# A change to a kernel

A Trainium2 kernel in raw Bass. Each change is traced through the code before it is run; then its result is given, and at the end why.

## The inputs

From the reference program:

~~~python
D_MODEL = 2048
BATCH = 1
SEQ = 128
DEPTH = 2
DEC_BATCH = 1
DEC_SEQ = 128
PAST_LEN = 128
GRID_W = 64
HEAD_DIM = 128
N_HEADS_A = D_MODEL // (2 * HEAD_DIM)
N_HEADS_B = D_MODEL // (2 * HEAD_DIM)
N_KV_B = max(1, N_HEADS_B // 4)
G_B = N_HEADS_B // N_KV_B
NA_ROWS = 8
NA_COLS = 16
WIN_B = 128
BLK = 128
D_RNN = D_MODEL
N_RG_BLOCKS = 16
RG_BLOCK = D_RNN // N_RG_BLOCKS
CONV_W = 4
CONV_PAD_L = 2
RG_C = 8.0
D_FF = 4 * D_MODEL
ROPE_BASE = 10000.0
EPS = 1e-6
NEG = -1e30
N_ATT_LAYERS = (DEPTH + 1) // 2
N_REC_LAYERS = DEPTH // 2
QA_W = N_HEADS_A * HEAD_DIM
QB_W = N_HEADS_B * HEAD_DIM
KVB_W = N_KV_B * HEAD_DIM
D_ATT_IN = 3 * QA_W + QB_W + 2 * KVB_W
D_ATT_OUT = QA_W + QB_W
kernel_name = "hybrid_diffusion_na_swa_rglru_step"
~~~

The reference program's inputs, by name, type and shape:

~~~text
x_prompt: float32 [1, 128, 2048]
x_sample: float32 [1, 128, 2048]
c: float32 [1, 2048]
cache_a_k: float32 [1, 1, 128, 8, 128]
cache_a_v: float32 [1, 1, 128, 8, 128]
cache_b_k: float32 [1, 1, 128, 2, 128]
cache_b_v: float32 [1, 1, 128, 2, 128]
state_rg_fwd: float32 [1, 1, 2048]
state_rg_bwd: float32 [1, 1, 2048]
c_ctx: float32 [2048]
w_ada: float32 [2, 2048, 12288]
b_ada: float32 [2, 12288]
g_pre_mix: float32 [2, 2048]
g_post_mix: float32 [2, 2048]
g_pre_ffn: float32 [2, 2048]
g_post_ffn: float32 [2, 2048]
w_att_in: float32 [1, 2048, 4608]
w_att_out: float32 [1, 2048, 2048]
sink_b: float32 [1, 2, 4]
rpb_a: float32 [1, 8, 15, 31]
w_rec_in: float32 [1, 2048, 4096]
conv_w: float32 [1, 4, 2048]
conv_b: float32 [1, 2048]
w_rg_a: float32 [1, 2, 16, 128, 128]
b_rg_a: float32 [1, 2, 2048]
w_rg_x: float32 [1, 2, 16, 128, 128]
b_rg_x: float32 [1, 2, 2048]
rg_lambda: float32 [1, 2, 2048]
w_rec_out: float32 [1, 2048, 2048]
w_ff1: float32 [2, 2048, 8192]
w_ff2: float32 [2, 8192, 2048]
~~~

## The kernel

This version passes the check below. Parts that the changes do not touch are left out, as marked.

~~~python
import concourse.bass as bass
from concourse import mybir
from contextlib import ExitStack
D = 2048
T = 128
NG = 2
P = 128
KC = D // P
FF = 4 * D
HD = 128
NA = 8
NKV = 2
QKV_W = 3 * NA * HD + NA * HD + 2 * NKV * HD
QA0, KA0, VA0, QB0, KB0, VB0 = 0, 1024, 2048, 3072, 4096, 4352
GRID_W = 64
RPB_ROWS, RPB_COLS = 15, 31
EPS = 1e-6
SCALE = float(HD) ** -0.5
BLK = 512
QKV_BLOCKS = QKV_W // BLK
TILE = 4
NRAW = 4
NSPLIT = 4
GELU_C = 0.7978845608028654
class Sweep:
    def __init__(self, name, n, mode, weight, col0, tiles, blocks, ada, ada_at, order, out, skew=True):
        self.name, self.n, self.mode = name, n, mode
        self.weight, self.col0 = weight, col0
        self.tiles, self.blocks = tiles, blocks
        self.ada, self.ada_at = ada, ada_at
        self.order = order
        self.out = out
        self.skew = skew
        self.halves = 2 * order.count("M")
        assert order.count("M") == tiles * blocks and len(order) % NRAW == 0
def plan(w):
    ma = "MA" * 4
    sweeps = [
        Sweep("ada0", 8, None, None, 0, 0, 0, "cols", (0, 0), "AAAA", None),
        Sweep("att_in_a", 4, "token", w["att_in"], 0, 4, 1, "gate", (0, 8), ma, "qkv"),
        Sweep("att_in_b", 5, "token", w["att_in"], 4, 4, 1, "cols", (0, 12), ma, "qkv"),
        Sweep("att_out_a", 3, "token", w["att_out"], 0, 4, 1, "cols", (0, 17), ma, "op"),
        Sweep("att_out_b", 1, "token", w["att_out"], 3, 4, 1, None, None, "MMMM", "op"),
        Sweep("ff1_0", 8, "feature", w["ff1_0"], 0, 4, 2, "cols", (1, 0), "MMA" * 4, "hidden"),
        Sweep("ff2_0", 4, "token", w["ff2_0"], 0, 16, 1, "gate", (0, 20), "MMA" * 4 + "M" * 8, "op", False),
        Sweep("rec_in_a", 4, "feature", w["rec_in"], 0, 4, 1, "gate", (1, 8), ma, "xr"),
        Sweep("rec_in_b", 4, "feature", w["rec_in"], 4, 4, 1, "cols", (1, 12), ma, "gr"),
        Sweep("rec_out", 4, "token", w["rec_out"], 0, 4, 1, "cols", (1, 16), ma, "op"),
        Sweep("ff1_1", 8, "feature", w["ff1_1"], 0, 4, 2, None, None, "M" * 8, "hidden"),
        Sweep("ff2_1", 4, "token", w["ff2_1"], 0, 16, 1, "gate", (1, 20), "MMA" * 4 + "M" * 8, "op", False),
    ]
    pos = half = ada = token = feature = gate = main = 0
    for s in sweeps:
        s.pos0, s.main0, s.half0, s.ada0, s.token0, s.feature0, s.gate0 = pos, main, half, ada, token, feature, gate
        pos += s.n * len(s.order)
        main += s.n * s.order.count("M")
        half += s.n * s.halves
        ada += s.n * bool(s.ada)
        gate += s.n * (s.ada == "gate")
        if s.mode == "token":
            token += s.n * s.blocks
        if s.mode == "feature":
            feature += s.n * s.blocks
    return sweeps
def hybrid_step(nc, A, out):
    fp32 = mybir.dt.float32
    fp32r = mybir.dt.float32r
    ALU = mybir.AluOpType
    ACT = mybir.ActivationFunctionType
    AX = mybir.AxisListType.X
    def tiles_of(w):
        return w.rearrange("(t c p) n -> t p c n", c=TILE, p=P)
    W = {
        "att_in": tiles_of(A["w_att_in"][0]), "att_out": tiles_of(A["w_att_out"][0]),
        "rec_in": tiles_of(A["w_rec_in"][0]), "rec_out": tiles_of(A["w_rec_out"][0]),
        "ff1_0": tiles_of(A["w_ff1"][0]), "ff1_1": tiles_of(A["w_ff1"][1]),
        "ff2_0": tiles_of(A["w_ff2"][0]), "ff2_1": tiles_of(A["w_ff2"][1]),
    }
    W_ada = [tiles_of(A["w_ada"][layer]) for layer in range(2)]
    S = {s.name: s for s in plan(W)}
    sweeps = list(S.values())
    for s in sweeps:
        s.early = {"att_in_a": 2, "att_out_a": 4, "ff1_0": 4, "rec_in_a": 4, "rec_out": 4, "ff1_1": 4}.get(s.name, 0)
    ctx = ExitStack()
    with ctx:
        def sb(name, shape, dt=fp32):
            return ctx.enter_context(nc.sbuf_tensor(name, shape, dt))
        def sem(name):
            return ctx.enter_context(nc.semaphore(name))
# ... lines 90 to 95 left out
        R = sb("R", [P, 16384])
# ... lines 97 to 101 left out
        ident = sb("ident", [P, P])
# ... lines 103 to 128 left out
        gr = R[:, 4096:8192].rearrange("p (c t) -> p c t", t=NG * T)
# ... lines 130 to 132 left out
        decay = R[:, 10240:12288].rearrange("p (c d n) -> p c d n", c=4, d=2)
        drive = R[:, 12288:14336].rearrange("p (c d n) -> p c d n", c=4, d=2)
        root = R[:, 14336:16384].rearrange("p (c d n) -> p c d n", c=4, d=2)
# ... lines 136 to 151 left out
        states = small[:, 96:96 + 2 * KC]
        state_rows = rpb[0:2 * KC, 0, :]
        CONV_W, CONV_B, B_A, B_X, LAM, H0 = 0, 64, 80, 112, 144, 176
        ps = [ctx.enter_context(nc.psum_tensor(f"bank{i}", [P, BLK], fp32)) for i in range(8)]
# ... lines 156 to 214 left out
        heads_ready = sem("heads_ready")
        conv_step = sem("conv_step")
        conv_ready = sem("conv_ready")
        gates_done = sem("gates_done")
        gates_read = sem("gates_read")
        roots_ready = sem("roots_ready")
        rg_step = sem("rg_step")
        scanned = sem("scanned")
        act_step = sem("act_step")
        gelu_square = sem("gelu_square")
        gelu_arg = sem("gelu_arg")
        gelu_tanh = sem("gelu_tanh")
        gelu_ready = sem("gelu_ready")
        y_ready = sem("y_ready")
        y_hi = sem("y_hi")
        y_split = sem("y_split")
        states_turned = sem("states_turned")
        state_rows_ready = sem("state_rows_ready")
        block = ctx.enter_context(nc.Block())
        def first(it):
            return isinstance(it, int) and it == 0
        def stream(s, it, p):
            return p % NRAW, 16 * (s.pos0 // NRAW + it * (len(s.order) // NRAW) + p // NRAW + 1)
        def released(s, it, p):
            if p >= NRAW:
                at, upto = (s, it), p - NRAW + 1
            elif first(it):
                k = sweeps.index(s)
                if k == 0:
                    return None
                b = sweeps[k - 1]
                at, upto = (b, b.n - 1), len(b.order) - NRAW + p + 1
            else:
                at, upto = (s, it - 1), len(s.order) - NRAW + p + 1
            b, i = at
            if b.order[upto - 1] == "M":
                return lo_ready, 2 * (b.main0 + i * b.order.count("M") + b.order[:upto].count("M"))
            return ada_used, TILE * b.ada0 + i * b.order.count("A") + b.order[:upto].count("A")
        def iterations(eng, s, body, before):
            body(s, 0, before)
            if s.n == 2:
                body(s, 1, (s, 0))
            elif s.n > 2:
                with eng.Fori(1, s.n) as it:
                    body(s, it, (s, it - 1))
            return s, s.n - 1
        class Steps:
            def __init__(self, eng, sem):
                self.eng, self.sem, self.n, self.ahead = eng, sem, 0, 0
            def __call__(self, ins):
                self.n += 1
                ins.then_inc(self.sem, 1)
                self.eng.wait_ge(self.sem, self.n + self.ahead)
        @block.sync
        def _(sp):
            def tiles(s, it, before):
                m = a = 0
                for p, kind in enumerate(s.order):
# ... lines 273 to 286 left out
            sp.dma_start(stage[0:96, 0, :], A["vectors"][0:96, :]).then_inc(vec_a_landed, 16)
            sp.dma_start(ident[:, :], A["ident"]).then_inc(id_landed, 16)
            sp.dma_start(sel[:, :], A["sel"]).then_inc(id_landed, 16)
            for s in sweeps:
                iterations(sp, s, tiles, None)
        @block.gpsimd
        def _(pool):
            def ada_loads(s, it, before):
                b = s.ada0 + it
                layer, col = s.ada_at
                if not isinstance(b, int) or b > 0:
                    pool.wait_ge(ada_row, b)
                src = A["b_ada"][layer:layer + 1, bass.ds((col + it) * BLK, BLK)]
                pool.dma_start(bias_rows[0:NG, :], src.broadcast_to([NG, BLK])).then_inc(bias_landed, 16)
                if s.ada == "gate":
                    name = "g_post_ffn" if col >= 20 else "g_post_mix"
                    pool.wait_ge(ada_fin, b)
                    src = A[name][layer:layer + 1, bass.ds(it * BLK, BLK)]
                    pool.dma_start(gain_rows[:, :], src.broadcast_to([P, BLK])).then_inc(gain_landed, 16)
            def rsqrt(n):
                pool.wait_ge(mean_ready, n)
                nc.gpsimd.tensor_tensor(rstd, mean, half_neg, ALU.pow).then_inc(rstd_ready, 1)
# ... lines 309 to 318 left out
            def load_rpb(quad):
                for r in range(2):
                    for rk in range(2):
                        at = 4 * quad * RPB_ROWS * RPB_COLS + (rk - r + 7) * RPB_COLS - 48
                        src = bass.AP(tensor=A["rpb_a"].tensor, offset=at,
                                      ap=[[1, GRID_W], [RPB_ROWS * RPB_COLS, 4], [1, GRID_W]])
                        pool.dma_start(rpb[GRID_W * r:GRID_W * (r + 1), :, GRID_W * rk:GRID_W * (rk + 1)], src)\
                            .then_inc(rpb_landed, 16)
# ... lines 327 to 349 left out
            rsqrt(5)
            iterations(pool, S["rec_in_a"], ada_loads, None)
            def rg_loads(s, it, before):
                for j in range(4):
                    if not (first(it) and j < 2):
                        pool.wait_ge(gates_done, 4 * it + j - 1)
                    for k, name in enumerate(("w_rg_a", "w_rg_x")):
                        src = A[name][0, :, bass.ds(4 * it + j, 1), :, :].rearrange("d o k j -> k d (o j)")
                        pool.dma_start(w_rg[:, j % 2, 2 * k:2 * k + 2, :], src).then_inc(rg_landed[j % 2], 16)
                ada_loads(s, it, before)
            pool.wait_ge(xt_ready, 3 * KC // 2)
            iterations(pool, S["rec_in_b"], rg_loads, None)
            pool.wait_ge(state_rows_ready, 1)
            pool.dma_start(out["new_rg_fwd"].rearrange("a b (n k) -> (a b n) k", k=P), state_rows[0:KC, :]).then_inc(stored, 16)
            pool.dma_start(out["new_rg_bwd"].rearrange("a b (n k) -> (a b n) k", k=P), state_rows[KC:2 * KC, :]).then_inc(stored, 16)
            iterations(pool, S["rec_out"], ada_loads, None)
            rsqrt(6)
            rsqrt(7)
            iterations(pool, S["ff2_1"], ada_loads, None)
            rsqrt(8)
            for k in range(4):
                pool.wait_ge(x_ready, 12 + k + 1)
                g, c = divmod(k, 2)
                pool.dma_start(out["y_prompt" if g == 0 else "y_sample"][0][:, c * 1024:(c + 1) * 1024],
                               x[:, g, c * 1024:(c + 1) * 1024]).then_inc(stored, 16)
            pool.wait_ge(stored, 16 * 10)
        @block.tensor
        def _(pe):
            def ada_tile(s, it, p, a):
                slot, landed = stream(s, it, p)
                b = s.ada0 + it
                pe.wait_ge(raw_landed[slot], landed)
                if a == 0 and not (isinstance(b, int) and b == 0):
                    pe.wait_ge(ada_row, b)
                if a == 0 and first(it) and s.name == "att_out_a":
                    pe.wait_ge(heads_ready, 4)
                for j in range(TILE):
                    mm = nc.tensor.matmul(ps[4][32 * j:32 * j + 32, :], cond[:, TILE * a + j, :],
                                          raw[:, slot, j, :], start=(a == 0), stop=(a == TILE - 1))
                mm.then_inc(ada_used, 1)
            def ada_end(s, it):
                b = s.ada0 + it
                pe.wait_ge(ada_row, b + 1)
                if not (isinstance(b, int) and b == 0):
                    pe.wait_ge(ada_fin, b)
                if s.name == "rec_in_a" and isinstance(it, int) and it == s.n - 1:
                    pe.wait_ge(gates_read, 4)
                if s.ada == "cols":
                    for m in range(BLK // P):
                        mm = nc.tensor.matmul(ps[5][:, NG * m:NG * m + NG], ada_rows[:, m * P:(m + 1) * P],
                                              sel[:, :], start=True, stop=True)
                else:
                    for g in range(NG):
                        mm = nc.tensor.matmul(ps[5 + g][:, :], sel[:, g:g + 1].broadcast_to([P, P]),
                                              ada_rows[:, :], start=True, stop=True)
                mm.then_inc(ada_small, 1)
            def token_half(s, h, g, hh, begin, end):
                for k in range(2):
                    c = (2 * hh + k) % KC
                    hi = xt[:, c, g * T:(g + 1) * T]
                    lo = xt[:, c, (NG + g) * T:(NG + g + 1) * T]
                    o = ps[g][:, :]
                    nc.tensor.matmul(o, hi, w_hi[:, h, k, :], start=(begin and k == 0), stop=False)
                    nc.tensor.matmul(o, hi, w_lo[:, h, k, :], start=False, stop=False)
                    mm = nc.tensor.matmul(o, lo, w_hi[:, h, k, :], start=False, stop=(end and k == 1))
                return mm
            def feature_half(s, h, m, hh, begin, end):
                for k in range(2):
                    c = (2 * hh + k) % KC
                    nc.tensor.matmul(ps[m][:, :], w_hi[:, h, k, m * P:(m + 1) * P], xt[:, c, :],
                                     start=(begin and k == 0), stop=False)
                    mm = nc.tensor.matmul(ps[m][:, 0:NG * T], w_lo[:, h, k, m * P:(m + 1) * P],
                                          xt[:, c, 0:NG * T], start=False, stop=(end and k == 1))
                return mm
            def rg_gates(it, j):
                n = 4 * it + j
                pe.wait_ge(rg_landed[j % 2], 32 * (2 * it + j // 2 + 1))
                pe.wait_ge(conv_ready, n + 1)
                if not (first(it) and j == 0):
                    pe.wait_ge(gates_read, n)
                if not first(it) and j == 0:
                    pe.wait_ge(ada_fin, S["rec_in_b"].ada0)
                for k in range(4):
                    at = (k % 2) * NG * T
                    mm = nc.tensor.matmul(ps[6 + k // 2][:, at:at + NG * T], w_rg[:, j % 2, k, :],
                                          xc[:, bass.ds(n, 1), :, :].rearrange("p o g t -> p (o g) t"), start=True, stop=True)
                mm.then_inc(gates_done, 1)
            def body(s, it, before):
                lanes = NG if s.mode == "token" else BLK // P
                m = a = 0
                for p, kind in enumerate(s.order):
                    if kind == "A":
                        ada_tile(s, it, p, a)
                        a += 1
                        if s.mode is None and a == 1 and before and before[0].ada:
                            ada_end(*before)
                        continue
                    b, t = divmod(m, s.tiles)
                    blk = it * s.blocks + b
                    for q in range(2):
                        hh = 2 * t + q
                        h = 2 * m + q
                        n = s.half0 + it * s.halves + h
                        if first(it) and b == 0 and s.xt_ready is not None:
                            s_, base, per = s.xt_ready
                            pe.wait_ge(s_, base + hh // per + 1)
                        if s.out == "gr" and hh < 4:
                            rg_gates(it, hh)
                        pe.wait_ge(lo_ready, n + 1)
                        if t == s.tiles - 1:
                            continue
                        for lane in range(lanes):
                            if hh == 0:
                                bank_free(s, blk, lane)
# ... lines 464 to 475 left out
                                    mm = feature_half(s, h % NSPLIT, lane, hh, False, q == 1)
                                if lane == lanes - 1:
                                    mm.then_inc(half_used, 1)
                                elif q == 1:
                                    mm.then_inc(g0_done if s.mode == "token" else chunk_done, 1)
                    m += 1
                    if m == 2 and before and before[0].ada and before[0].skew:
                        ada_end(*before)
                    if not s.skew and m == 11:
                        ada_end(s, it)
            def bank_free(s, blk, lane):
                if s.mode == "token":
                    n = NG * (s.token0 + blk) - NG + lane + 1
                    if s.out == "qkv":
                        if not (first(blk) and s.token0 == 0):
                            pe.wait_ge(out_read_act, n)
                    elif not (first(blk) and s.name == "att_out_a"):
                        pe.wait_ge(out_read_dve, n - NG * QKV_BLOCKS)
                    if first(blk) and lane == 0 and s.feature0:
# ... lines 495 to 500 left out
            def turn_normed(n):
                pe.wait_ge(diag_ready, n + 1)
                for j in range(KC // 2):
                    if j >= 3:
                        pe.wait_ge(mod_ready, n * KC // 2 + j - 2)
                    for c in range(2):
                        for g in range(NG):
                            at = (c * NG + g) * T
                            mm = nc.tensor.matmul(ps[5 + j % 3][:, at:at + T], x[:, g, (2 * j + c) * P:(2 * j + c + 1) * P],
                                                  diag[:, g, :], start=True, stop=True)
                    mm.then_inc(turned, 1)
# ... lines 512 to 572 left out
            pe.wait_ge(id_landed, 32)
            nc.tensor.transpose(ps[5][:, 0:96], stage[0:96, 0, :], ident[0:96, 0:96]).then_inc(vec_turned, 1)
            pe.wait_ge(vec_r_landed, 32)
            nc.tensor.transpose(ps[6][:, 0:112], stage[0:112, 1, :], ident[0:112, 0:112])
            nc.tensor.transpose(ps[6][:, 112:208], stage[0:96, 2, :], ident[0:96, 0:96]).then_inc(vec_turned, 1)
            pe.wait_ge(vec_ready, 2)
            pe.wait_ge(cond_ready, 1)
# ... lines 580 to 585 left out
            for i in range(4):
                attention(i)
            last = iterations(pe, S["att_out_a"], body, None)
            last = iterations(pe, S["att_out_b"], body, last)
            turn_normed(1)
            last = iterations(pe, S["ff1_0"], body, None)
            last = iterations(pe, S["ff2_0"], body, last)
            turn_normed(2)
            last = iterations(pe, S["rec_in_a"], body, None)
            last = iterations(pe, S["rec_in_b"], body, last)
            ada_end(*last)
            pe.wait_ge(scanned, KC)
            pe.wait_ge(gates_read, KC)
            nc.tensor.matmul(ps[7][0:2 * KC, 0:P], states, ident[:, :], start=True, stop=True).then_inc(states_turned, 1)
            last = iterations(pe, S["rec_out"], body, None)
            ada_end(*last)
            turn_normed(3)
            last = iterations(pe, S["ff1_1"], body, None)
            last = iterations(pe, S["ff2_1"], body, last)
        @block.scalar
        def _(act):
            def split(s, it, h):
                n = s.half0 + it * s.halves + h
# ... lines 609 to 621 left out
                nc.scalar.activation(w_hi[:, h % NSPLIT, :, :], raw[:, slot, 2 * q:2 * q + 2, :], ACT.Copy)\
                    .then_inc(hi_ready, 1)
            def split_early(name, h0, h1):
                for h in range(h0, h1):
                    split(S[name], 0, h)
            def out_ready(s, blk, g):
                if g == 0:
                    act.wait_ge(g0_done, s.token0 + blk + 1)
                else:
                    act.wait_ge(half_used, s.half0 + (blk + 1) * 2 * s.tiles)
            def token_out(s, blk, g):
                out_ready(s, blk, g)
                if s.out == "qkv":
                    nc.scalar.activation(qkv[:, g, bass.ds((s.col0 + blk) * BLK, BLK)], ps[g][:, :], ACT.Copy)\
                        .then_inc(out_read_act, 1)
                else:
                    act.wait_ge(out_read_act, NG * (s.token0 + blk) + g)
                    nc.scalar.activation(ps[7][:, :], ps[g][:, :], ACT.Square,
                                         accum_out=ssq[:, g, bass.ds(s.col0 + blk, 1)]).then_inc(out_read_act, 1)
            def feature_out(s, blk, m):
                if m < 3:
                    act.wait_ge(chunk_done, 3 * (s.feature0 + blk) + m + 1)
                else:
                    act.wait_ge(half_used, s.half0 + (blk + 1) * 2 * s.tiles)
                dst = hidden[:, bass.ds(4 * (s.col0 + blk) + m, 1), :]
                if s.out == "xr":
                    dst = gel[:, m:m + 1, :]
                    if m == 0 and not first(blk):
                        act.wait_ge(conv_ready, 4 * blk)
                nc.scalar.activation(dst, ps[m][:, NG * T:2 * NG * T].rearrange("p (o t) -> p o t", o=1), ACT.Copy)\
                    .then_inc(lo_copied, 1)
            def rg_tanhs(it, j):
                n = 4 * it + j
                steps.n, steps.ahead = 0, n * 2
                act.wait_ge(gates_done, n + 1)
                if not first(it):
                    act.wait_ge(scanned, n - 3)
                for d in range(2):
                    cols = [vec_r[:, bass.ds(base + d * KC + n, 1)] for base in (B_A, LAM, B_X)]
                    fast = lam_exp2[:, bass.ds(d * KC + n, 1)]
                    steps(nc.scalar.activation(th_a[:, d, :], ps[6][:, d * NG * T:(d + 1) * NG * T],
                                               ACT.Tanh, scale=0.5, bias=cols[0]))
                    nc.scalar.activation(root[:, j, d, :], th_a[:, d, :], ACT.Tanh, scale=cols[1], bias=cols[1])
                    nc.scalar.activation(decay[:, j, d, :], th_a[:, d, :], ACT.Exp, scale=fast, bias=fast)
                    e = nc.scalar.activation(drive[:, j, d, :], ps[7][:, d * NG * T:(d + 1) * NG * T],
                                             ACT.Tanh, scale=0.5, bias=cols[2])
                e.then_inc(gates_read, 1)
            def rg_roots(it):
                act.wait_ge(gates_read, 4 * it + 4)
                flat = root.rearrange("p c d n -> p (c d n)")
                nc.scalar.activation(flat, flat, ACT.Sqrt).then_inc(roots_ready, 1)
            def gelu_squares(blk):
                act.wait_ge(chunk_read, 4 * (S["rec_in_b"].feature0 + blk) + 4)
                if first(blk):
                    act.wait_ge(conv_ready, KC)
                else:
                    act.wait_ge(y_ready, blk)
                nc.scalar.activation(gel, gr[:, bass.ds(4 * blk, 4), :], ACT.Square,
                                     scale=(0.044715 * GELU_C) ** 0.5).then_inc(gelu_square, 1)
            def gelu_tanhs(blk):
                act.wait_ge(gelu_arg, blk + 1)
                nc.scalar.activation(gel, gel, ACT.Tanh).then_inc(gelu_tanh, 1)
            def body(s, it, before):
                for b in range(s.blocks):
                    last = (s, it * s.blocks + b - 1) if b else (before and (before[0], before[1] * before[0].blocks + before[0].blocks - 1))
                    for hh in range(2 * s.tiles):
# ... lines 688 to 693 left out
                        if last and last[0].mode == "feature" and hh == 1:
                            for m in range(4):
                                feature_out(*last, m)
                        if s.out == "gr":
                            if last[0] is s and hh == 3:
                                gelu_squares(last[1])
                            if last[0] is s and hh == 5:
                                gelu_tanhs(last[1])
                            if 1 <= hh <= 4:
                                rg_tanhs(it, hh - 1)
                            if hh == 5:
                                rg_roots(it)
            def flush(last):
                s, it = last
                blk = it * s.blocks + s.blocks - 1
                if s.mode == "token":
                    for g in range(NG):
                        token_out(s, blk, g)
                else:
                    for m in range(4):
                        feature_out(s, blk, m)
            def squares_of_x(n):
                for k in range(4):
                    g, c = divmod(k, 2)
                    if n == 0:
                        act.wait_ge(x_landed, 32)
                    else:
                        act.wait_ge(x_ready, 4 * (n - 1) + k + 1)
                    nc.scalar.activation(junk[:, k, :], x[:, g, c * 1024:(c + 1) * 1024], ACT.Square,
                                         accum_out=ssq_x[:, g, c:c + 1]).then_inc(ssq_ready, 1)
            def norm(n):
                for j in range(KC // 2):
                    act.wait_ge(mod_ready, n * KC // 2 + j + 1)
                    nc.scalar.activation(xt[:, 2 * j:2 * j + 2, 0:NG * T],
                                         h_mod[:, j % 2].rearrange("p c g t -> p c (g t)"), ACT.Copy).then_inc(mod_hi, 1)
# ... lines 729 to 785 left out
            norm(2)
            last = iterations(act, S["rec_in_a"], body, None)
            last = iterations(act, S["rec_in_b"], body, last)
            split_early("rec_out", 0, 2)
            flush(last)
            split_early("rec_out", 2, 4)
            gelu_squares(3)
            for pair in range(KC // 2):
                if pair == 6:
                    gelu_tanhs(3)
                act.wait_ge(y_ready, pair // 2 + 1)
                nc.scalar.activation(xt[:, 2 * pair:2 * pair + 2, 0:NG * T],
                                     xc[:, 2 * pair:2 * pair + 2].rearrange("p c g t -> p c (g t)"), ACT.Copy)\
                    .then_inc(y_hi, 1)
            last = iterations(act, S["rec_out"], body, None)
            split_early("ff1_1", 0, 2)
            flush(last)
            split_early("ff1_1", 2, 4)
            squares_of_x(3)
            norm(3)
            last = iterations(act, S["ff1_1"], body, None)
            last = iterations(act, S["ff2_1"], body, last)
            flush(last)
        @block.vector
        def _(dve):
            steps = Steps(dve, dve_step)
            V = nc.vector
            def split(s, it, h):
                n = s.half0 + it * s.halves + h
                t, q = divmod(h, 2)
                slot = [i for i, k in enumerate(s.order) if k == "M"][t] % NRAW
                dve.wait_ge(hi_ready, n + 1)
                if s.tiles == 16:
                    c = 2 * h % KC
                    V.tensor_tensor(xt[:, c:c + 2, NG * T:2 * NG * T], hidden[:, 2 * h:2 * h + 2, :],
                                    xt[:, c:c + 2, 0:NG * T].bitcast(fp32), ALU.subtract)
                V.tensor_tensor(w_lo[:, h % NSPLIT, :, :], raw[:, slot, 2 * q:2 * q + 2, :],
                                w_hi[:, h % NSPLIT, :, :].bitcast(fp32), ALU.subtract).then_inc(lo_ready, 1)
            def split_early(name, h0, h1):
                for h in range(h0, h1):
                    split(S[name], 0, h)
            def token_out(s, blk, g):
                if s.out == "op":
                    dve.wait_ge(out_read_act, NG * (s.token0 + blk) + g + 1)
                    dst = gate[:, g, bass.ds((s.col0 + blk) * BLK, BLK)]
                    V.tensor_tensor(dst, ps[g][:, :], dst, ALU.mult).then_inc(out_read_dve, 1)
            def feature_out(s, blk, m):
                n = 4 * (s.feature0 + blk) + m
                dve.wait_ge(lo_copied, n + 1)
                dst = hidden[:, bass.ds(4 * (s.col0 + blk) + m, 1), :].rearrange("p o t -> p (o t)")
                if s.out == "xr":
                    dst = gel[:, m, :]
                V.tensor_tensor(dst, ps[m][:, 0:NG * T], dst, ALU.add).then_inc(chunk_read, 1)
                if s.out == "hidden":
                    dve.wait_ge(chunk_read, n + 1)
                    V.scalar_tensor_tensor(out=dst, in0=dst, scalar=0.0, in1=dst, op0=ALU.max, op1=ALU.mult)\
                        .then_inc(hidden_ready, 1)
            def ada_rows_out(s, it):
                b = s.ada0 + it
                dve.wait_ge(ada_used, TILE * (b + 1))
                dve.wait_ge(bias_landed, 16 * (b + 1))
                if not (isinstance(b, int) and b == 0):
                    dve.wait_ge(ada_small, b)
                V.tensor_tensor(ada_rows[:, :], ps[4][:, :], bias_rows[:, :], ALU.add).then_inc(ada_row, 1)
            def ada_store(s, it):
                b = s.ada0 + it
                dve.wait_ge(ada_small, b + 1)
                if s.ada == "cols":
                    base = s.ada_at[1] - (12 if s.ada_at[1] >= 12 else 0)
                    flat = ada_cols[:, :, :, :].rearrange("p a c g -> p (a c g)")
                    V.tensor_copy(flat[:, bass.ds((base + it) * 4 * NG, 4 * NG)], ps[5][:, 0:4 * NG]).then_inc(ada_fin, 1)
                else:
                    dve.wait_ge(gain_landed, 16 * (s.gate0 + it + 1))
                    for g in range(NG):
                        e = V.tensor_tensor(gate[:, g, bass.ds(it * BLK, BLK)], ps[5 + g][:, :], gain_rows[:, :], ALU.mult)
                    e.then_inc(ada_fin, 1)
            def body(s, it, before):
# ... lines 863 to 867 left out
                for b in range(s.blocks):
                    last = (s, it * s.blocks + b - 1) if b else (before and (before[0], before[1] * before[0].blocks + before[0].blocks - 1))
                    for hh in range(2 * s.tiles):
# ... lines 871 to 878 left out
                        if last and last[0].mode == "feature" and hh == 1:
                            for m in range(4):
                                feature_out(*last, m)
                        if last and last[0].out == "xr" and hh == 3:
                            convolve(last[1])
                        if s.out == "gr":
                            if 2 <= hh <= 5:
                                rg_drive(it, hh - 2)
                            if last[0] is s and hh == 3:
                                gelu_arguments(last[1])
                            if last[0] is s and hh == 6:
                                outputs(last[1])
                            if hh >= 6:
                                rg_scan(it, 2 * (hh - 6))
                                rg_scan(it, 2 * (hh - 6) + 1)
                        if before and before[0].ada and before[0].skew and b == 0:
                            if hh == 2:
                                ada_rows_out(*before)
                            if hh == 7:
                                ada_store(*before)
                        if not s.skew and hh == 19:
                            ada_rows_out(s, it)
                        if not s.skew and hh == 25:
                            ada_store(s, it)
            def gate_of(s, blk):
                return {"att_out_a": 12, "att_out_b": 12, "ff2_0": S["ff2_0"].ada0 + blk + 1,
                        "rec_out": S["rec_in_a"].ada0 + 4, "ff2_1": S["ff2_1"].ada0 + blk + 1}[s.name]
            def flush(last):
                s, it = last
                blk = it * s.blocks + s.blocks - 1
                if s.mode == "token":
                    if s.out == "op":
                        dve.wait_ge(ada_fin, gate_of(s, blk))
                    for g in range(NG):
                        token_out(s, blk, g)
                else:
                    for m in range(4):
                        feature_out(s, blk, m)
            def mean_of(sums, b):
                steps(V.tensor_reduce(mean, sums, AX, ALU.add))
                V.tensor_scalar(mean, mean, 1.0 / D, EPS, ALU.mult, ALU.add).then_inc(mean_ready, 1)
            def residual(n, ahead=None):
                dve.wait_ge(out_read_dve, NG * (blocks_done[n] - QKV_BLOCKS))
                mean_of(ssq, 4)
                if ahead:
                    split_early(ahead, 2, 3)
                dve.wait_ge(rstd_ready, 2 * n)
                for k in range(4):
                    g, c = divmod(k, 2)
                    cols = slice(c * 1024, (c + 1) * 1024)
                    V.scalar_tensor_tensor(out=x[:, g, cols], in0=gate[:, g, cols], scalar=rstd[:, g:g + 1],
                                           in1=x[:, g, cols], op0=ALU.mult, op1=ALU.add).then_inc(x_ready, 1)
                if ahead:
                    split_early(ahead, 3, 4)
            def norm(n, gain):
                dve.wait_ge(ssq_ready, 4 * (n + 1))
                mean_of(ssq_x, 2)
                dve.wait_ge(ada_fin, norm_ada[n])
                steps(V.scalar_tensor_tensor(out=gs, in0=ada_cols[:, 1], scalar=1.0,
                                             in1=vec_a[:, gain:gain + KC].unsqueeze(2).broadcast_to([P, KC, NG]),
                                             op0=ALU.add, op1=ALU.mult))
                dve.wait_ge(rstd_ready, 2 * n + 1)
                for g in range(NG):
                    e = V.tensor_scalar(diag[:, g, :], ident[:, :], rstd[:, g:g + 1], None, ALU.mult)
                e.then_inc(diag_ready, 1)
                def rest(j):
                    dve.wait_ge(mod_hi, n * KC // 2 + j + 1)
                    V.tensor_tensor(xt[:, 2 * j:2 * j + 2, NG * T:2 * NG * T],
                                    h_mod[:, j % 2].rearrange("p c g t -> p c (g t)"),
                                    xt[:, 2 * j:2 * j + 2, 0:NG * T].bitcast(fp32), ALU.subtract).then_inc(xt_ready, 1)
                for j in range(KC // 2):
                    dve.wait_ge(turned, n * KC // 2 + j + 1)
                    if j >= 2:
                        dve.wait_ge(xt_ready, n * KC // 2 + j - 1)
                    for c in range(2):
                        for g in range(NG):
                            at = (c * NG + g) * T
                            e = V.tensor_scalar(h_mod[:, j % 2, c, g, :], ps[5 + j % 3][:, at:at + T],
                                                gs[:, 2 * j + c, g:g + 1], ada_cols[:, 0, 2 * j + c, g:g + 1],
                                                ALU.mult, ALU.add)
                    e.then_inc(mod_ready, 1)
                    if j:
                        rest(j - 1)
                rest(KC // 2 - 1)
            def rope():
# ... lines 964 to 973 left out
                V.tensor_tensor(x1, x1, rope_a, ALU.subtract)
                V.tensor_tensor(x2, x2, rope_b, ALU.add).then_inc(roped, 1)
            def attention(i):
                near = i < 2
# ... lines 978 to 984 left out
                if near:
                    steps(V.tensor_tensor(rpb[:, :, :], ps[4][:, :].rearrange("p (h t) -> p h t", h=4),
                                          window[:, :].unsqueeze(1).broadcast_to([P, 4, T]), ALU.add))
                    V.scalar_tensor_tensor(out=prob_s[:, :, 0:T], in0=ps[6][:, :].rearrange("p (h t) -> p h t", h=4),
                                           scalar=SCALE, in1=rpb[:, :, :], op0=ALU.mult, op1=ALU.add).then_inc(bias_used, 1)
                    dve.wait_ge(bias_used, i + 1)
                dve.wait_ge(scores_scaled, i + 1)
# ... lines 992 to 1015 left out
            def decay_rates():
                lam = vec_r[:, LAM:LAM + 2 * KC]
                L = [lam_t[:, a, :] for a in range(6)]
# ... lines 1019 to 1035 left out
            def convolve(blk):
                def param(base, m):
                    return vec_r[:, bass.ds(base + 4 * blk + m, 1)]
                def wait_taps(k):
                    dve.wait_ge(conv_step, 3 * blk + k)
                dve.wait_ge(chunk_read, 4 * (S["rec_in_a"].feature0 + blk) + 4)
                xs = [xr[:, m] for m in range(4)]
                ys = [xc[:, bass.ds(4 * blk + m, 1)].rearrange("p o g t -> p (o g) t") for m in range(4)]
                for m in range(4):
                    e = V.tensor_scalar(ys[m], xs[m], param(CONV_W + 2 * KC, m), param(CONV_B, m), ALU.mult, ALU.add)
                e.then_inc(conv_step, 1)
                for k, (tap, back) in enumerate(((0, 2), (1, 1))):
                    wait_taps(k + 1)
                    for m in range(4):
                        e = V.scalar_tensor_tensor(out=ys[m][:, :, back:], in0=xs[m][:, :, 0:T - back],
                                                   scalar=param(CONV_W + tap * KC, m), in1=ys[m][:, :, back:],
                                                   op0=ALU.mult, op1=ALU.add)
                    e.then_inc(conv_step, 1)
                wait_taps(3)
                for m in range(4):
                    V.scalar_tensor_tensor(out=ys[m][:, :, 0:T - 1], in0=xs[m][:, :, 1:T],
                                           scalar=param(CONV_W + 3 * KC, m), in1=ys[m][:, :, 0:T - 1],
                                           op0=ALU.mult, op1=ALU.add).then_inc(conv_ready, 1)
            rg = Steps(dve, rg_step)
            RG_STEPS = 4
            def rg_drive(it, j):
                n = 4 * it + j
                rg.n, rg.ahead = 2 * j, it * 4 * RG_STEPS
                dve.wait_ge(gates_read, n + 1)
                x_c = xc[:, bass.ds(n, 1)].rearrange("p o g t -> p o (g t)").broadcast_to([P, 2, NG * T])
                v = drive[:, j]
                rg(V.scalar_tensor_tensor(out=v, in0=v, scalar=1.0, in1=x_c, op0=ALU.add, op1=ALU.mult))
                rg(V.scalar_tensor_tensor(out=v, in0=decay[:, j], scalar=1.0, in1=v, op0=ALU.add, op1=ALU.mult))
            def rg_scan(it, j):
                n = 4 * it + j
                rg.n, rg.ahead = 8 + 2 * j, it * 4 * RG_STEPS
                dve.wait_ge(roots_ready, it + 1)
                rg(V.tensor_tensor(drive[:, j], drive[:, j], root[:, j], ALU.mult))
                for d in range(2):
                    for g in range(NG):
                        way = slice(None, None, -1) if d else slice(None)
                        a, b, h = (z[:, j, d, g * T:(g + 1) * T][:, way] for z in (decay, drive, root))
                        h0 = 0.0 if g == 0 else vec_r[:, bass.ds(H0 + d * KC + n, 1)]
                        e = V.tensor_tensor_scan(h, a, b, h0, ALU.mult, ALU.add)
                rg(e)
                for d in range(2):
                    end = 0 if d else T - 1
                    V.tensor_scalar(states[:, bass.ds(d * KC + n, 1)], root[:, j, d, end:end + 1], 0.5, None, ALU.mult)
                V.tensor_tensor(xc[:, bass.ds(n, 1)].rearrange("p o g t -> p (o g t)"), root[:, j, 0, :],
                                root[:, j, 1, :], ALU.add).then_inc(scanned, 1)
            def gelu_arguments(blk):
                dve.wait_ge(gelu_square, blk + 1)
                V.scalar_tensor_tensor(out=gel, in0=gel, scalar=GELU_C, in1=gr[:, bass.ds(4 * blk, 4), :],
                                       op0=ALU.add, op1=ALU.mult).then_inc(gelu_arg, 1)
            def outputs(blk):
                dve.wait_ge(gelu_tanh, blk + 1)
                V.scalar_tensor_tensor(out=gel, in0=gel, scalar=1.0, in1=gr[:, bass.ds(4 * blk, 4), :],
                                       op0=ALU.add, op1=ALU.mult).then_inc(gelu_ready, 1)
                dve.wait_ge(gelu_ready, blk + 1)
                dve.wait_ge(scanned, 4 * blk + 4)
                y = xc[:, bass.ds(4 * blk, 4)].rearrange("p c g t -> p c (g t)")
                V.scalar_tensor_tensor(out=y, in0=gel, scalar=0.25, in1=y, op0=ALU.mult, op1=ALU.mult)\
                    .then_inc(y_ready, 1)
# ... lines 1099 to 1135 left out
            norm(1, 4 * KC)
            last = iterations(dve, S["ff1_0"], body, None)
            last = iterations(dve, S["ff2_0"], body, last)
            split_early("rec_in_a", 0, 2)
            flush(last)
            residual(2, "rec_in_a")
            norm(2, 3 * KC)
            last = iterations(dve, S["rec_in_a"], body, None)
            last = iterations(dve, S["rec_in_b"], body, last)
            split_early("rec_out", 0, 2)
            flush(last)
            split_early("rec_out", 2, 4)
            gelu_arguments(3)
            for pair in range(KC // 2):
                if pair == 6:
                    outputs(3)
                dve.wait_ge(y_hi, pair + 1)
                V.tensor_tensor(xt[:, 2 * pair:2 * pair + 2, NG * T:2 * NG * T],
                                xc[:, 2 * pair:2 * pair + 2].rearrange("p c g t -> p c (g t)"),
                                xt[:, 2 * pair:2 * pair + 2, 0:NG * T].bitcast(fp32), ALU.subtract).then_inc(y_split, 1)
            ada_rows_out(*last)
            ada_store(*last)
            dve.wait_ge(states_turned, 1)
            V.tensor_copy(state_rows, ps[7][0:2 * KC, 0:P]).then_inc(state_rows_ready, 1)
            last = iterations(dve, S["rec_out"], body, None)
            split_early("ff1_1", 0, 2)
            flush(last)
            ada_rows_out(*last)
            ada_store(*last)
            residual(3, "ff1_1")
            norm(3, 5 * KC)
            last = iterations(dve, S["ff1_1"], body, None)
            last = iterations(dve, S["ff2_1"], body, last)
            flush(last)
            residual(4)
_OUTS = [("y_prompt", (1, T, D)), ("y_sample", (1, T, D)),
# ... lines 1172 to 1174 left out
_WHOLE = ["x_prompt", "x_sample", "cache_a_k", "cache_a_v", "cache_b_k", "cache_b_v", "w_ada", "b_ada",
# ... lines 1176 to 1193 left out
def kernel(**inputs):
# ... lines 1195 to 1205 left out
    for name, a in host.items():
        arrays[f"in_{name}"] = a
        A[name] = nc.dram_tensor(f"in_{name}", a.shape, mybir.dt.from_np(a.dtype), kind="ExternalInput").ap()
    for name, shape in _OUTS:
        out[name] = nc.dram_tensor(f"out_{name}", shape, mybir.dt.float32, kind="ExternalOutput").ap()
# ... lines 1211 to 1214 left out
~~~

## The check

Each version is built for the chip and then run in the instruction-level simulator with its race detector on. The run must end, and the outputs must be finite and agree with the reference within bounds. A version can fail by a data race, a semaphore race, a deadlock, NaN or inf, wrong values, a read of memory that it has not written, or a refusal by the build. The simulator fills memory that was never written with NaN and refuses most reads of bytes that still belong to an earlier tile. The race detector takes semaphore waits and drains, with what follows from them, as order. Queue order serves between TensorE's matmuls and transposes, except in the row-tile case below; on another engine it does not order a compute instruction's write after an earlier compute instruction's read, whatever the distance. It also counts as data races, when nothing orders them, two engines on one PSUM bank and 32-partition quadrant, reads included; two matmuls from different row tiles of one tiling mode into one bank and quadrant; and two Pool instructions in which different Q7 cores both read or both write the same 16 partitions, the cores being counted from each operand's start partition. A wait on an engine's compute instruction covers its earlier compute instructions. Most reads of SBUF or PSUM bytes last written under another tensor's name are refused, padding included.

## Change 1, to the kernel above

~~~diff
--- before.py
+++ after.py
@@ -80,7 +80,7 @@
     S = {s.name: s for s in plan(W)}
     sweeps = list(S.values())
     for s in sweeps:
-        s.early = {"att_in_a": 2, "att_out_a": 4, "ff1_0": 4, "rec_in_a": 4, "rec_out": 4, "ff1_1": 4}.get(s.name, 0)
+        s.early = {"att_in_a": 2, "att_out_a": 4, "ff1_0": 4, "rec_in_a": 4, "rec_out": 6, "ff1_1": 4}.get(s.name, 0)
     ctx = ExitStack()
     with ctx:
         def sb(name, shape, dt=fp32):
@@ -218,7 +218,8 @@
         gates_done = sem("gates_done")
         gates_read = sem("gates_read")
         roots_ready = sem("roots_ready")
-        rg_step = sem("rg_step")
+        drive_step = sem("drive_step")
+        scan_step = sem("scan_step")
         scanned = sem("scanned")
         act_step = sem("act_step")
         gelu_square = sem("gelu_square")
@@ -233,6 +234,7 @@
         block = ctx.enter_context(nc.Block())
         def first(it):
             return isinstance(it, int) and it == 0
+        RG_GATES_AT, RG_TANHS_AT, RG_DRIVE_AT, RG_SCAN_AT = (0, 1, 3, 5), (1, 3, 5, 6), (2, 4, 6, 7), (0, 2, 3, 5)
         def stream(s, it, p):
             return p % NRAW, 16 * (s.pos0 // NRAW + it * (len(s.order) // NRAW) + p // NRAW + 1)
         def released(s, it, p):
@@ -359,12 +361,12 @@
                 ada_loads(s, it, before)
             pool.wait_ge(xt_ready, 3 * KC // 2)
             iterations(pool, S["rec_in_b"], rg_loads, None)
+            iterations(pool, S["rec_out"], ada_loads, None)
+            rsqrt(6)
+            rsqrt(7)
             pool.wait_ge(state_rows_ready, 1)
             pool.dma_start(out["new_rg_fwd"].rearrange("a b (n k) -> (a b n) k", k=P), state_rows[0:KC, :]).then_inc(stored, 16)
             pool.dma_start(out["new_rg_bwd"].rearrange("a b (n k) -> (a b n) k", k=P), state_rows[KC:2 * KC, :]).then_inc(stored, 16)
-            iterations(pool, S["rec_out"], ada_loads, None)
-            rsqrt(6)
-            rsqrt(7)
             iterations(pool, S["ff2_1"], ada_loads, None)
             rsqrt(8)
             for k in range(4):
@@ -453,8 +455,8 @@
                         if first(it) and b == 0 and s.xt_ready is not None:
                             s_, base, per = s.xt_ready
                             pe.wait_ge(s_, base + hh // per + 1)
-                        if s.out == "gr" and hh < 4:
-                            rg_gates(it, hh)
+                        if s.out == "gr" and hh in RG_GATES_AT:
+                            rg_gates(it, RG_GATES_AT.index(hh))
                         pe.wait_ge(lo_ready, n + 1)
                         if t == s.tiles - 1:
                             continue
@@ -479,7 +481,7 @@
                                 elif q == 1:
                                     mm.then_inc(g0_done if s.mode == "token" else chunk_done, 1)
                     m += 1
-                    if m == 2 and before and before[0].ada and before[0].skew:
+                    if m == (3 if s.out == "gr" else 2) and before and before[0].ada and before[0].skew:
                         ada_end(*before)
                     if not s.skew and m == 11:
                         ada_end(s, it)
@@ -594,11 +596,11 @@
             last = iterations(pe, S["rec_in_a"], body, None)
             last = iterations(pe, S["rec_in_b"], body, last)
             ada_end(*last)
+            last = iterations(pe, S["rec_out"], body, None)
             pe.wait_ge(scanned, KC)
-            pe.wait_ge(gates_read, KC)
-            nc.tensor.matmul(ps[7][0:2 * KC, 0:P], states, ident[:, :], start=True, stop=True).then_inc(states_turned, 1)
-            last = iterations(pe, S["rec_out"], body, None)
+            nc.tensor.matmul(ps[6][0:2 * KC, 0:P], states, ident[:, :], start=True, stop=True).then_inc(states_turned, 1)
             ada_end(*last)
+            pe.wait_ge(state_rows_ready, 1)
             turn_normed(3)
             last = iterations(pe, S["ff1_1"], body, None)
             last = iterations(pe, S["ff2_1"], body, last)
@@ -697,11 +699,11 @@
                         if s.out == "gr":
                             if last[0] is s and hh == 3:
                                 gelu_squares(last[1])
-                            if last[0] is s and hh == 5:
+                            if last[0] is s and hh == 4:
                                 gelu_tanhs(last[1])
-                            if 1 <= hh <= 4:
-                                rg_tanhs(it, hh - 1)
-                            if hh == 5:
+                            if hh in RG_TANHS_AT:
+                                rg_tanhs(it, RG_TANHS_AT.index(hh))
+                            if hh == 7:
                                 rg_roots(it)
             def flush(last):
                 s, it = last
@@ -793,6 +795,7 @@
             for pair in range(KC // 2):
                 if pair == 6:
                     gelu_tanhs(3)
+                    split_early("rec_out", 4, 6)
                 act.wait_ge(y_ready, pair // 2 + 1)
                 nc.scalar.activation(xt[:, 2 * pair:2 * pair + 2, 0:NG * T],
                                      xc[:, 2 * pair:2 * pair + 2].rearrange("p c g t -> p c (g t)"), ACT.Copy)\
@@ -882,15 +885,14 @@
                         if last and last[0].out == "xr" and hh == 3:
                             convolve(last[1])
                         if s.out == "gr":
-                            if 2 <= hh <= 5:
-                                rg_drive(it, hh - 2)
+                            if last[0] is s and hh in RG_SCAN_AT:
+                                rg_scan(last[1], RG_SCAN_AT.index(hh))
+                            if hh in RG_DRIVE_AT:
+                                rg_drive(it, RG_DRIVE_AT.index(hh))
                             if last[0] is s and hh == 3:
                                 gelu_arguments(last[1])
                             if last[0] is s and hh == 6:
                                 outputs(last[1])
-                            if hh >= 6:
-                                rg_scan(it, 2 * (hh - 6))
-                                rg_scan(it, 2 * (hh - 6) + 1)
                         if before and before[0].ada and before[0].skew and b == 0:
                             if hh == 2:
                                 ada_rows_out(*before)
@@ -1056,28 +1058,27 @@
                     V.scalar_tensor_tensor(out=ys[m][:, :, 0:T - 1], in0=xs[m][:, :, 1:T],
                                            scalar=param(CONV_W + 3 * KC, m), in1=ys[m][:, :, 0:T - 1],
                                            op0=ALU.mult, op1=ALU.add).then_inc(conv_ready, 1)
-            rg = Steps(dve, rg_step)
-            RG_STEPS = 4
+            drive_steps, scan_steps = Steps(dve, drive_step), Steps(dve, scan_step)
             def rg_drive(it, j):
                 n = 4 * it + j
-                rg.n, rg.ahead = 2 * j, it * 4 * RG_STEPS
+                drive_steps.n, drive_steps.ahead = 0, 2 * n
                 dve.wait_ge(gates_read, n + 1)
                 x_c = xc[:, bass.ds(n, 1)].rearrange("p o g t -> p o (g t)").broadcast_to([P, 2, NG * T])
                 v = drive[:, j]
-                rg(V.scalar_tensor_tensor(out=v, in0=v, scalar=1.0, in1=x_c, op0=ALU.add, op1=ALU.mult))
-                rg(V.scalar_tensor_tensor(out=v, in0=decay[:, j], scalar=1.0, in1=v, op0=ALU.add, op1=ALU.mult))
+                drive_steps(V.scalar_tensor_tensor(out=v, in0=v, scalar=1.0, in1=x_c, op0=ALU.add, op1=ALU.mult))
+                drive_steps(V.scalar_tensor_tensor(out=v, in0=decay[:, j], scalar=1.0, in1=v, op0=ALU.add, op1=ALU.mult))
             def rg_scan(it, j):
                 n = 4 * it + j
-                rg.n, rg.ahead = 8 + 2 * j, it * 4 * RG_STEPS
+                scan_steps.n, scan_steps.ahead = 0, 2 * n
                 dve.wait_ge(roots_ready, it + 1)
-                rg(V.tensor_tensor(drive[:, j], drive[:, j], root[:, j], ALU.mult))
+                scan_steps(V.tensor_tensor(drive[:, j], drive[:, j], root[:, j], ALU.mult))
                 for d in range(2):
                     for g in range(NG):
                         way = slice(None, None, -1) if d else slice(None)
                         a, b, h = (z[:, j, d, g * T:(g + 1) * T][:, way] for z in (decay, drive, root))
                         h0 = 0.0 if g == 0 else vec_r[:, bass.ds(H0 + d * KC + n, 1)]
                         e = V.tensor_tensor_scan(h, a, b, h0, ALU.mult, ALU.add)
-                rg(e)
+                scan_steps(e)
                 for d in range(2):
                     end = 0 if d else T - 1
                     V.tensor_scalar(states[:, bass.ds(d * KC + n, 1)], root[:, j, d, end:end + 1], 0.5, None, ALU.mult)
@@ -1144,23 +1145,27 @@
             last = iterations(dve, S["rec_in_b"], body, last)
             split_early("rec_out", 0, 2)
             flush(last)
+            ada_rows_out(*last)
             split_early("rec_out", 2, 4)
             gelu_arguments(3)
+            ada_store(*last)
             for pair in range(KC // 2):
                 if pair == 6:
+                    for j in range(4):
+                        if j >= 2:
+                            split_early("rec_out", 2 + j, 3 + j)
+                        rg_scan(3, j)
                     outputs(3)
                 dve.wait_ge(y_hi, pair + 1)
                 V.tensor_tensor(xt[:, 2 * pair:2 * pair + 2, NG * T:2 * NG * T],
                                 xc[:, 2 * pair:2 * pair + 2].rearrange("p c g t -> p c (g t)"),
                                 xt[:, 2 * pair:2 * pair + 2, 0:NG * T].bitcast(fp32), ALU.subtract).then_inc(y_split, 1)
-            ada_rows_out(*last)
-            ada_store(*last)
-            dve.wait_ge(states_turned, 1)
-            V.tensor_copy(state_rows, ps[7][0:2 * KC, 0:P]).then_inc(state_rows_ready, 1)
             last = iterations(dve, S["rec_out"], body, None)
             split_early("ff1_1", 0, 2)
             flush(last)
             ada_rows_out(*last)
+            dve.wait_ge(states_turned, 1)
+            V.tensor_copy(state_rows, ps[6][0:2 * KC, 0:P]).then_inc(state_rows_ready, 1)
             ada_store(*last)
             residual(3, "ff1_1")
             norm(3, 5 * KC)
~~~

### Trace

1. Hunks in order.
- `s.early` for rec_out goes 4→6 (w_hi/w_lo slots 0 and 1 are used a second time before the sweep).
- `rg_step` splits into `drive_step` and `scan_step`.
- The `RG_*_AT` tuples move gates, tanhs, drives and scans to other half indices.
- Pool: the state stores go after `rsqrt(7)`.
- PE: gates at hh 0,1,3,5; `ada_end` at m==3 when out is "gr"; the states matmul goes after rec_out, into `ps[6]`, without the `gates_read` wait; a `state_rows_ready` wait precedes `turn_normed(3)`.
- ACT: tanhs at 1,3,5,6, roots at 7, gelu tanh at 4, early splits 4 and 5 at pair 6.
- DVE: scans of the previous iteration at 0,2,3,5, drives at 2,4,6,7; the last four scans at pair 6; `ada_rows_out`/`ada_store` earlier; state copy after rec_out.

2. Step counts. Drive n makes two increments and waits 2n+1, 2n+2; scan n likewise on its own semaphore. With `rg_scan(last[1], ...)` at it=1..3 and `rg_scan(3, j)` afterwards, n runs 0..15 in order. Iteration 1 interleaves scan 0, scan 1, drive 4, scan 2, drive 5, scan 3, drives 6 and 7; each semaphore is still monotone, with all increments from DVE.

3. Do decay, drive and root, with four slots, survive the later scan? In iteration 1, `rg_tanhs` j=0 (n=4) waits `scanned` n-3 = 1, incremented by scan 0 at DVE hh 0. j=1 waits 2 (DVE hh 2), j=2 waits 3 (hh 3), j=3 waits 4 (hh 5). ACT reaches these at hh 1,3,5,6. In iteration 3, n=12..15 waits 9..12, the scans of iteration 2. The `scanned` increment sits on the last DVE instruction of the scan, so earlier reads of the slot are covered. Overwriting is ordered.

4. Inside a scan: the multiply reads root and is waited on by `scan_steps` before the scans write root; the second step is waited on before states and xc read root. The xc[n] overwrite follows the PE read through gates_done, gates_read and roots_ready, and follows the drive's xc read through `drive_steps`. `rg_roots(it)` waits `gates_read` 4it+4, so all four root slots hold the new tanhs, each written after its old scan. Closed by `act.wait_ge(gates_read, 4 * it + 4)`.

5. Does the interleaving cycle? Middle trip, it=1.
- PE hh 0 gate 4 waits gates_read 4 and `ada_fin`; both come from iteration 0.
- PE hh 1 gate 5 waits gates_read 5, from ACT hh 1, which waits scan 0 on DVE hh 0, which waits roots_ready 1 from ACT hh 7 of iteration 0.
- PE hh 3 gate 6 waits ACT hh 3; PE hh 5 gate 7 waits ACT hh 5, needing gates_done 7 from PE hh 3 and scan 2 from DVE hh 3.
- DVE hh 2, 4, 6, 7 drives wait ACT hh 1, 3, 5, 6.

Every edge listed here points to an equal or earlier half, in code order.

6. Gelu: ACT hh 3 squares, DVE hh 3 arguments, ACT hh 4 tanh, DVE hh 6 outputs. Outputs(it-1) waits `scanned` 4(it-1)+4, finished at DVE hh 5. Squares of the next block wait `y_ready`. Order holds.

7. First trip of `ada_end(rec_in_a, 3)`: it writes ps[5] and ps[6]. It waits gates_read 4, and the fourth gate is issued at hh 5, which precedes m==3 because m becomes 3 after hh 4 and 5. With m==2 the fourth gate would have come later; the moved condition matches. ACT needs hh 6 for j=3: tile p=6, slot 2, released by the lo_ready of p=2; the stream ahead of it at p=5 needs the ada tile at p=1. PE has passed both. Split slot 2 was last used at h=2, also passed. DVE stores at hh 7 after drive 3; iteration 1's gate waits `ada_fin` up to `S["rec_in_b"].ada0`, which is that store. No bank conflict and no cycle.

8. The w_rg load waits gates_done 4it+j-1, so j=3 of iteration 0 needs two gates done and gate 3 sits at hh 5. The following `ada_loads` needs ada_row from DVE hh 2. This proceeds.

9. After rec_in_b: DVE `ada_rows_out(*last)` needs only ada_used and the bias; PE `ada_end(*last)` then reaches ps[5]; `ada_store` follows gelu_arguments(3). gelu_arguments(3) needs gelu_square 4, which needs y_ready 3 from outputs(2) in iteration 3 at hh 6, and flushed chunk_read. All precede. Pool's rec_out bias loads no longer sit behind the states.

10. Early splits 4 and 5 reuse slots 0 and 1 of rec_out itself. Can they wait for ever? Half 4 is tile p=4, raw slot 0, whose reload needs lo_ready of halves 0 and 1, split before the pairs. w_hi slot 0 needs PE to finish half 0: chunks 0 and 1, pair 0, `y_split` 1; half 1 needs pair 1. DVE has issued pairs 0..5 by then, ACT likewise, with y_ready up to 3. PE's path is `ada_end` then rec_out p=0, before any ada tile. The split's wait and `xt_ready` assignment are among the left-out lines; the printed shape `base + hh // per + 1` with one y_split per pair fits. Then DVE pair 6 takes hi_ready for halves 4 and 5, which ACT issues before waiting y_ready 4, so outputs(3) can be reached. gelu_tanh(3) precedes those splits on ACT.

11. lo_ready and hi_ready order: halves 0..5 then the body from 6, if the left-out body lines skip by `s.early`; the value 6 is set to match both early calls. Slot overwrite of w_lo is behind hi_ready.

12. States: scans write all 32 columns by `scanned` 16; PE waits that, and it implies gates_read 16 through roots_ready, so the dropped wait follows. ps[6] has no other user during rec_out: its `ada_end` is "cols", ps[5], and the Square output uses ps[7]. ACT's own last tanh read of ps[7] is behind its gates_read 16 wait in `rg_roots(3)`. TensorE writing PSUM and VectorE reading fp32 from it is legal by the Trainium skill's PSUM page, which also requires guarding by bank; here `states_turned` guards the DVE read, and `pe.wait_ge(state_rows_ready, 1)` guards turn_normed's rewriting of ps[6].

13. Tail order: DVE ada_rows_out (PE body done), waits states_turned, copies, then ada_store waits PE's `ada_end(*last)`, issued after the matmul and needing only ada_row and ada_fin. Pool takes rsqrt 6 and 7 from residual(3) and norm(3), then stores rows already written; the `stored` total remains 10. No loop appears.

14. Weighing: no failing access found. The riskiest is the reuse of split slots for halves 4 and 5 while DVE still owes pairs 6 and 7; it is closed by PE halves 0 and 1 needing only y_split 1 and 2, with the split's own left-out wait as residual doubt. A second risk, the banks in step 7, is closed by `gates_read` 4 and `ada_fin`. The forecast is a pass.

Verdict before the run: it passes the check (chance of passing: 83 in 100).

### Result

The version passed the check.

## Why change 1 passed

A near version deadlocked:

~~~text
DeadlockException: Deadlock detected!
simulate(): machine quiescent with 21 timeline(s) still parked — deadlock:
  core 0 I-1052: parked on SemWait { wait: SyncWait { sync_type: semaphore, id: 107, ant_name: Some("ada_used"), wait_mode: sem_ge_imm, wait_value: Some(161), wait_reg: None }, receive_overhead_ns: 0 }
  core 0 I-12633: parked on SemWait { wait: SyncWait { sync_type: semaphore, id: 104, ant_name: Some("hi_ready"), wait_mode: sem_ge_imm, wait_value: Some(429), wait_reg: None }, receive_overhead_ns: 7 }
[cut]
~~~

From that version to this one:

~~~diff
--- before.py
+++ after.py
@@ -362,10 +362,10 @@
             pool.wait_ge(xt_ready, 3 * KC // 2)
             iterations(pool, S["rec_in_b"], rg_loads, None)
+            iterations(pool, S["rec_out"], ada_loads, None)
+            rsqrt(6)
+            rsqrt(7)
             pool.wait_ge(state_rows_ready, 1)
             pool.dma_start(out["new_rg_fwd"].rearrange("a b (n k) -> (a b n) k", k=P), state_rows[0:KC, :]).then_inc(stored, 16)
             pool.dma_start(out["new_rg_bwd"].rearrange("a b (n k) -> (a b n) k", k=P), state_rows[KC:2 * KC, :]).then_inc(stored, 16)
-            iterations(pool, S["rec_out"], ada_loads, None)
-            rsqrt(6)
-            rsqrt(7)
             iterations(pool, S["ff2_1"], ada_loads, None)
             rsqrt(8)
@@ -597,9 +597,9 @@
             last = iterations(pe, S["rec_in_b"], body, last)
             ada_end(*last)
+            last = iterations(pe, S["rec_out"], body, None)
             pe.wait_ge(scanned, KC)
-            pe.wait_ge(gates_read, KC)
-            nc.tensor.matmul(ps[7][0:2 * KC, 0:P], states, ident[:, :], start=True, stop=True).then_inc(states_turned, 1)
-            last = iterations(pe, S["rec_out"], body, None)
+            nc.tensor.matmul(ps[6][0:2 * KC, 0:P], states, ident[:, :], start=True, stop=True).then_inc(states_turned, 1)
             ada_end(*last)
+            pe.wait_ge(state_rows_ready, 1)
             turn_normed(3)
             last = iterations(pe, S["ff1_1"], body, None)
@@ -1161,10 +1161,10 @@
                                 xc[:, 2 * pair:2 * pair + 2].rearrange("p c g t -> p c (g t)"),
                                 xt[:, 2 * pair:2 * pair + 2, 0:NG * T].bitcast(fp32), ALU.subtract).then_inc(y_split, 1)
-            dve.wait_ge(states_turned, 1)
-            V.tensor_copy(state_rows, ps[7][0:2 * KC, 0:P]).then_inc(state_rows_ready, 1)
             last = iterations(dve, S["rec_out"], body, None)
             split_early("ff1_1", 0, 2)
             flush(last)
             ada_rows_out(*last)
+            dve.wait_ge(states_turned, 1)
+            V.tensor_copy(state_rows, ps[6][0:2 * KC, 0:P]).then_inc(state_rows_ready, 1)
             ada_store(*last)
             residual(3, "ff1_1")
~~~

The weakest place is the early split of rec_out halves 4 and 5 at pair 6. It stands before `rg_scan(3, 2)` and `rg_scan(3, 3)`. Half 4 reuses `w_hi` slot 0 (`h % NSPLIT`), so ACT should need PE to finish rec_out half 0 first; that wait is left out.

The pass holds because `last = iterations(pe, S["rec_out"], body, None)` now stands before `pe.wait_ge(scanned, KC)`. Halves 0 and 1 need only pairs 0 and 1.

In the near version PE waited for `scanned` 16 before rec_out. The count 16 needs the last two scans, which sit behind DVE's split of half 4. rec_out's `half0` is 424, so that split waits `hi_ready` 428 + 1 = 429, the value parked at I-12633. The other park fits: `ada_used` 161 is 4 * 40 + 1, rec_out's first ada tile, so likely the weight stream waits to reload slot 1 while PE has not entered rec_out. The rule is the code's own cycle of waits; the message supplies the two values.

The DVE and Pool moves belong with it. The state copy now follows rec_out's last `ada_rows_out`, which needs Pool's rec_out bias loads, so Pool must not wait for `state_rows_ready` before them (that mix not run). Because ACT's Square writes `ps[7]` in rec_out, the states use `ps[6]`, and `pe.wait_ge(state_rows_ready, 1)` guards its reuse.

On a chip. No chip run of this version is shown, and a pass in the simulator leaves that open.

The trace in hindsight. The forecast was right. Step 10 decided it: it asked whether halves 4 and 5 could wait for ever and closed this with "PE's path is `ada_end` then rec_out p=0". It did not spell out that a `scanned` wait there would close a cycle.

Step 9 is false in "needs only ada_used and the bias": `ada_rows_out` also waits `ada_small` b. Here b is 36 + 3 = 39, a count that the `ada_store` in rec_in_b's last trip had already waited for, so the conclusion stands.

Steps 10 and 11 rested on left-out lines: the split's slot wait, `xt_ready` and the skip by `s.early`. The pass settles those for the simulator.

To carry over. When weight splits are queued early ahead of work that another engine waits for, check that the consumer which frees the reused split slots can start without that work, and move its wait and the waits tied to it together.
